# A change to a kernel

A Trainium2 kernel in raw Bass. Each change is traced through the code before it is run; then its result is given, and at the end why.

## The inputs

From the reference program:

~~~python
D_MODEL = 1024
BATCH = 1
SEQ = 256
DEPTH = 2
HEAD_DIM = 64
BLOCK = 128
LRU_WIDTH = D_MODEL // 2
LRU_BLOCKS = 8
LRU_BLOCK = LRU_WIDTH // LRU_BLOCKS
CONV_WIDTH = 4
LRU_C = 8.0
FOX_HEADS = (D_MODEL // 2) // HEAD_DIM
DIL_HEADS = (D_MODEL // 2) // HEAD_DIM
DIL_PATTERN = ((128, 1), (512, 4), (2048, 16))
SWA_Q_HEADS = (D_MODEL // 2) // HEAD_DIM
SWA_KV_HEADS = 2
SWA_WINDOW = 128
MEM_LEN = 256
XA_HEADS = 4
XA_HEAD_DIM = D_MODEL // XA_HEADS
D_FF = 4 * D_MODEL
ROPE_THETA = 10000.0
EPS = 1e-6
N_EVEN = (DEPTH + 1) // 2
N_ODD = DEPTH // 2
FOX_W = FOX_HEADS * HEAD_DIM
DIL_W = DIL_HEADS * HEAD_DIM
SWA_QW = SWA_Q_HEADS * HEAD_DIM
SWA_KW = SWA_KV_HEADS * HEAD_DIM
AB_IN = 2 * LRU_WIDTH + 3 * FOX_W + FOX_HEADS
AB_MIX = LRU_WIDTH + FOX_W
CD_IN = 3 * DIL_W + SWA_QW + 2 * SWA_KW
CD_MIX = DIL_W + SWA_QW
DEPTH_2 = 1
GRID_W = 64
N_Q_HEADS = 8
N_KV_HEADS = 2
ATTN_WIDTH = N_Q_HEADS * HEAD_DIM
KV_WIDTH = N_KV_HEADS * HEAD_DIM
Q_BLOCK = 128
DN_HEADS = 8
def setup_inputs(seed=0):
    out = dict(first_inputs(seed))
    for name, value in second_inputs(seed + 1).items():
        if name != "x":
            out[name + "_2"] = value
    return out
def setup_inputs(seed=0):
    import zlib
    import numpy as np
    out = dict(_drawn_inputs(seed))
    spreads = {}
    factors = {'lru_b_a': 8.0,
     'lru_b_i': 3.425,
     'cd_sink': 8.0,
     'xa_norm': 3.073,
     'b_ada_2': 5.005,
     'norm1_w_2': 3.358,
     'q_norm_w_2': 8.0,
     'k_norm_w_2': 8.0,
     'dn_norm_w_2': 7.719,
     'norm2_w_2': 3.332}
    for name, (base, spread) in spreads.items():
        noise = np.random.default_rng([zlib.crc32(name.encode()), seed]).standard_normal(out[name].shape)
        drawn = base * np.exp(spread * noise) if base else spread * noise
        out[name] = __import__('jax').numpy.asarray(drawn.astype(out[name].dtype))
    for name, factor in factors.items():
        out[name] = (out[name] * factor).astype(out[name].dtype)
    return out
~~~

## The kernel

This version passes the check below. Parts that the changes do not touch are left out, as marked.

~~~python
import math
from contextlib import ExitStack
import numpy as np
import concourse.bass as bass
from concourse import mybir
F32 = mybir.dt.float32
ALU = mybir.AluOpType
ACT = mybir.ActivationFunctionType
AX = mybir.AxisListType
P = 128
S = 256
D = 1024
DC = D // P
# ... lines 14 to 17 left out
NE = 16
CAP = 2 * S // NE
# ... lines 20 to 23 left out
SLOTS = 6
UNIT = DC * 512
NB = 32
COLS = {}
# ... lines 28 to 36 left out
CONS = {}
# ... lines 38 to 44 left out
def constants():
    c = np.zeros((P, NCON), np.float32)
    def put(name, a):
        at, n = CONS[name]
# ... lines 49 to 93 left out
def dense_units(a):
    ada_units = {}
    units = []
# ... lines 97 to 133 left out
def program(nc, a, out, plan):
    ctx = ExitStack()
    with ctx:
        def sb(name, n):
            return ctx.enter_context(nc.sbuf_tensor(name, [P, n], F32))
        def sem(name):
            return ctx.enter_context(nc.semaphore(name))
        ring = sb("ring", SLOTS * UNIT)
        xTt, hTt, side = sb("xT", DC * S), sb("hT", DC * S), sb("side", 2080)
        cols, cons, small_w = sb("cols", NCOL), sb("cons", NCON), sb("small_w", 64 + 256 + 128)
        arena, lru_w_, rtp = sb("arena", 13104), sb("lru_w", 1024), sb("root_pairs", 1024)
        more, rt, rs, sml = sb("more", 1280), sb("root", S), sb("rstd", S), sb("sml", 760)
        pb = ctx.enter_context(nc.psum_tensor("pb", [P, 8, 512], F32))
# ... lines 147 to 153 left out
        def col(name, i=0, n=1):
            at = COLS[name][0] + i
# ... lines 156 to 158 left out
        ident, ones, eps = con("ident"), con("ones"), con("eps")
# ... lines 160 to 162 left out
        w_f, w_ba, w_rt = view(small_w, 0, DC, 8), view(small_w, 64, DC, 32), view(small_w, 320, DC, NE)
        xT, hT, memT = view(xTt, 0, DC, S), view(hTt, 0, DC, S), view(side, 0, DC, S)
# ... lines 165 to 202 left out
        rw = [more[0:NE, S * i:S * (i + 1)] for i in range(4)]
        Ph, Pq = view(arena, 10240, 2, 512), view(side, 1024, 2, 2 * P)
        tg, hg = view(side, 0, 2, S), view(side, 512, 2, S)
        hgT, yq, PGq = view(side, 1536, 2, 2, P), view(arena, 11264, 2, S), view(arena, 11776, 2, S)
# ... lines 207 to 214 left out
        csil, modc, g1s, g2s, wq8, hgt1 = small(8), small(48), small(8), small(8), small(1), small(8)
        beta, gl, gct, ekd = small(2, NE), small(2, NE), small(2, NE), small(2, NE)
        sp_a = [small(2, NE) for _ in range(4)]
        alog = small(NE)
        betaF, betaS = small(2, 4, 2), small(2, 4, 2)
        aff, selc, raff = small(2, NE), small(2, NE), small(2)
        top8, warm, eps2, gg, spare = small(8), small(1), small(1), small(8), small(4)
        units = [(a["w_dense"][u], *size) for u, size in enumerate(plan[0])]
        ada_units = plan[1]
        GATES_AT = plan[2]
        NDENSE = len(units)
        NU = 6
        LSLOT, ASLOT, TSLOT, GSLOT, R0, R1 = ((GATES_AT - SLOTS + i) % SLOTS for i in range(SLOTS))
        slot_of = [u % SLOTS for u in range(GATES_AT)] + [R0, R1, R0, R1, R0, R1, LSLOT, R0]
        d_LT, d_AT, d_TT = (view(ring, i * UNIT, 2, 16, P) for i in (LSLOT, ASLOT, TSLOT))
        def last_in(slot, u):
            before = [v for v in range(u) if slot_of[v] == slot]
            return before[-1] if before else None
        def slot_at(i):
            return (ring, i * UNIT) if i < SLOTS else ((arena, 4096), (arena, 0))[i - SLOTS]
        def slot_ap(u):
            w, nr, ncol = units[u]
            t, at = slot_at(slot_of[u])
            if u >= NDENSE:
                return t[:, at:at + UNIT]
            return t[:, at:at + (nr // P) * ncol].rearrange("p (c n) -> p c n", n=ncol)
        ESLOT = [ASLOT, TSLOT, SLOTS, R1, SLOTS + 1, LSLOT, R0, GSLOT]
        for e in range(NE):
            for j in range(NU):
                units.append((a["w_experts"][NU * e + j], D, 512))
                slot_of.append(ESLOT[(NU * e + j) % len(ESLOT)])
        nth = [slot_of[:u + 1].count(slot_of[u]) for u in range(len(units))]
        sga, sgd = view(ring, GSLOT * UNIT, DC, S), view(ring, GSLOT * UNIT + DC * S, DC, S)
        loaded = [sem(f"slot_loaded{i}") for i in range(SLOTS + 2)]
        filled = [sem(f"bank_filled{i}") for i in range(8)]
        freed = [sem(f"bank_freed{i}") for i in range(8)]
        small_w_in, filler_ready = sem("small_weights_loaded"), sem("filler_rows")
        small_in, late_in, lru_w_in = sem("small_loaded"), sem("constants_loaded"), sem("lru_w_loaded")
        x_in, mem_in, out_sent = sem("x_loaded"), sem("mem_loaded"), sem("out_sent")
        hs_ready = sem("h_scaled")
        vw_ready, vh_ready, vp_ready, v_ready = sem("value_weights_summed"), sem("memory_summed"), sem("value_copied"), sem("values")
        ws_ready, q_copied, q_ready = sem("weights_and_rows_summed"), sem("first_product_copied"), sem("quarters")
        norm_sq, h_ready = sem("norm_squares"), sem("h_ready")
        sum_ready, raw_ready, raw_act = sem("squares_summed"), sem("raw_rows"), sem("raw_rows_scalar")
        mn_ready = sem("mem_normed")
        pads, uc_ready, gin_ready, gth_ready = sem("pads_zeroed"), sem("u_convolved"), sem("gelu_inner"), sem("gelu_tanh")
        hb_ready, ly_ready, la_ready = sem("half_biases"), sem("lru_exponent"), sem("lru_decay")
        lw_ready, lx_ready, lru_out = sem("lru_ratio"), sem("lru_root"), sem("lru_out")
        sp_abs, sp_exp, f_ready = sem("softplus_abs"), sem("softplus_exp"), sem("forget_cumulated")
        rot_ready = sem("rotated")
        mx_ready, p_ready, pn_ready, pt_ready = sem("row_max"), sem("probs_raw"), sem("probs_scaled"), sem("probs_turned")
        hid_ready = sem("mlp_squared")
        c_tanh, c_ready, ada_ready = sem("c_tanh"), sem("c_silu"), sem("modulation_rows_summed")
        cin_ready, cv_ready, cvt_ready, cvs_ready = sem("conv_in"), sem("convolved"), sem("conv_tanh"), sem("conv_silu")
        l2_sq, l2_ready = sem("head_squares"), sem("head_normed")
        ba_th, g_ready, gc_ready, gx_ready = sem("beta_tanh"), sem("log_decay"), sem("cumulated"), sem("decay_rate")
        dd_ready, dec_ready, er_ready = sem("decay_diff"), sem("decay_exp"), sem("decay_row_exp")
        kg_ready, kd_ready, ekd_ready, ekx_ready = sem("decayed_kq"), sem("decayed_k_rows"), sem("tile_decay"), sem("tile_exp")
        dn_ready, dzt_ready = sem("delta_gated"), sem("dz_tanh")
        mg_ready = sem("merged")
# ... lines 275 to 281 stand in the diff
        one_ready, tt_zero, t64_zero, solved = sem("identity"), sem("diagonals_zeroed"), sem("wide_zeroed"), sem("solved")
        inv_ready, s_zero = sem("head_roots_inverted"), sem("states_zeroed")
        blk_d, inv_d, invT_d = (nc.dram_tensor(name, (P, NB * NB), F32).ap() for name in ("blocks", "inverses", "inverses_turned"))
        block = ctx.enter_context(nc.Block())
        fillings = {}
        marks = [0] * 8
        taken = [0] * 8
# ... lines 289 to 292 left out
        for _s, _h in STAGES:
            FIRST_HEAD[_s] = sum(HEADS[s] for s in FIRST_HEAD)
# ... lines 295 to 299 left out
        HALF = (slice(0, 4), slice(4, 8))
        TOK = (slice(0, P), slice(P, S))
        FEAT = (slice(0, S), slice(S, 2 * S))
        product_done, down_unit, value_unit = {}, {}, {}
        def wide_sum(k):
            return wsum[2][:, k, :] if k < 3 else rs[:, :]
# ... lines 306 to 314 left out
        def rows_of(g, n=NB):
            return slice(n * g, n * g + n)
        def copied(eng, *names):
            for name in names:
                b, _, use = fillings[name]
                eng.wait_ge(freed[b], use)
# ... lines 321 to 327 left out
        def half(h):
            return slice(HD * (h % 2), HD * (h % 2) + HD)
        @block.tensor
        def _(pe):
            at, bank, hs = [0], [0], [0]
            def fill(name, b=None):
                if b is None:
                    b = bank[0]
                    bank[0] = (b + 1) % 4
                if taken[b]:
                    pe.wait_ge(freed[b], taken[b])
                taken[b] += 1
                fillings[name] = (b, None, taken[b])
                return pb[:, b, :]
            def mark(ins, name, complete=True, u=None):
                b, _, use = fillings[name]
                marks[b] += 1
                ins.then_inc(filled[b], 1)
                if complete:
                    fillings[name] = (b, marks[b], use)
                if u is not None:
                    unit_read[u] = (b, marks[b])
            def take():
                while at[0] in ada_units:
# ... lines 352 to 358 stand in the diff
            def chunk_wait(signal):
                base = hs[0]
                hs[0] += 8
                return lambda k: pe.wait_ge(signal, base + k + 1)
            def columns(tag, rhs, kc=DC, ready=None, middle=None, banks=(None, None), order=None):
                w, u = take()
                nt = w.shape[2] // P
# ... lines 366 to 411 left out
            def gates(n, part, parts, b=None):
                if part == 0:
# ... lines 414 to 417 left out
                for m in range(2 * DC * part // parts, 2 * DC * (part + 1) // parts):
# ... lines 419 to 421 left out
                if part == parts - 1:
# ... lines 423 to 428 left out
            def project(k, half_=None, first=False, final=False):
                for c in range(DC) if half_ is None else range(4 * half_, 4 * half_ + 4):
                    w, u = proj["w"][c // 4]
                    last = nc.tensor.matmul(proj["banks"][c // 2][:, (c % 2) * S:(c % 2 + 1) * S],
                                            w[:, k, (c % 4) * P:(c % 4 + 1) * P], yT[:, k, :],
                                            start=first and c % 2 == 0, stop=final, skip_group_check=True)
                    if final and c % 2:
                        mark(last, f"{proj['tag']}{c // 4}_{c % 4 // 2}", u=u if c % 4 == 3 else None)
            def between_fox(h, part):
                if h < 4:
                    if h + part == 0:
                        return
                    if part == 0:
                        pe.wait_ge(lru_out, h + 1)
                    project(h, part, first=h == 0)
                elif h < 6:
                    copied(pe, f"o{2 * (h - 4)}")
                    project(h, part)
                elif h + part == 7:
# ... lines 448 to 453 left out
            def between_cd(g, part):
                if g >= 2 and (g + part) % 2 == 1:
                    c = (g - 2) // 2
                    copied(pe, f"o{FIRST_HEAD['dil'] + 2 * c}")
                    project(c, 1 - part, first=c == 0)
            def between_cross(stage, h, part):
                if h and (h > 1 or part):
                    k = 2 * (h - 1) - 1 + part
                    copied(pe, f"o{FIRST_HEAD[stage] + k // 2}")
                    project(k, first=k == 0)
            def paired(items, ready, between, lead, values):
# ... lines 465 to 483 left out
                def turn(item):
                    for e in range(2):
# ... lines 486 to 488 left out
                        for kb, qb in ((0, 0), (0, 1), (1, 1)):
                            c = kb * P + qb * P
                            last = nc.tensor.transpose(ps[:, c:c + P], pr2[:, n % 4, qb, kb * P:(kb + 1) * P], ident)
# ... lines 492 to 528 left out
            def attention(stage, ready, between=None):
# ... lines 530 to 534 left out
                def turn(h):
# ... lines 536 to 538 left out
                    for kb in range(2):
                        for qb in range(2):
                            c = kb * S + qb * P
                            last = nc.tensor.transpose(ps[:, c:c + P], pr[:, n % 2, qb, kb * P:(kb + 1) * P], ident)
# ... lines 543 to 575 left out
            def quad(q):
                return slice(CAP * q, CAP * q + CAP)
            def gate_up(e):
                ps = fill(f"gu{e}", e % 2)
                for m in range(4):
                    w, u = take()
                    w = w.rearrange("p (k q n) -> p k q n", k=2, q=4)
                    for k in range(2):
                        for q in range(4):
                            last = mm(ps[quad(q), :], xe[m // 2][:, 2 * (m % 2) + k, e * CAP:(e + 1) * CAP], w[:, k, q, :],
                                      m == 0 and k == 0, m == 3 and k == 1)
                    mark(last, f"gu{e}", m == 3, u)
            def turn_gates(e):
                pe.wait_ge(PG_ready, e + 1)
                ps = fill(f"pg{e}", 2)
                for t in range(TT):
                    last = nc.tensor.transpose(ps[:, t * P:(t + 1) * P], Pq[:, e % 2, t * P:(t + 1) * P], ident)
                mark(last, f"pg{e}")
            def turn_hidden(e):
                pe.wait_ge(hg_ready, e + 1)
                ps = fill(f"ht{e}", 2)
                for c in range(2):
                    last = nc.tensor.transpose(ps[:, c * P:(c + 1) * P], hg[:, e % 2, c * P:(c + 1) * P], ident)
                mark(last, f"ht{e}")
            def down(e):
                copied(pe, f"ht{e}")
                ps = fill(f"dn{e}", 3)
                for m in range(2):
                    w, u = take()
# ... lines 605 to 623 stand in the diff
            pe.wait_ge(small_in, 32)
            norm("ab")
            ready = chunk_wait(h_ready)
            pe.wait_ge(small_w_in, 16)
            ps = fill("ab_f")
            for k in range(DC):
# ... lines 630 to 653 left out
            def cross(layer):
# ... lines 655 to 657 left out
                for i in range(2):
# ... lines 659 to 668 left out
                    for n, (j, l, r, sums, weights) in enumerate((((0, 0), "11", "11", 0, 0), ((3, 1), "12", "21", 0, 0),
# ... lines 670 to 678 left out
                        for k in range(4):
                            last = nc.tensor.matmul(pv[j[0]][:, FEAT[j[1]]], rows_[l](k), cols_[r](k),
                                                    start=k == 0 and n < 4, stop=k == 3, skip_group_check=True)
# ... lines 682 to 695 left out
                attention(stage, all_copied, lambda h, part: between_cross(stage, h, part))
# ... lines 697 to 706 left out
            def mlp(layer):
# ... lines 708 to 714 left out
                for i in range(8):
# ... lines 716 to 730 left out
                    for n in order:
# ... lines 732 to 734 left out
                        for k in range(4):
                            if side_ == 0 and n < 2 and k % 2 == 0:
                                pe.wait_ge(hid_ready, 16 * layer + 4 * g + 2 * n + k // 2 + 1)
                            last = nc.tensor.matmul(pq[j[0]][:, FEAT[j[1]]], rows_[l](k), cols_[r](k),
                                                    start=g == 0 and k == 0 and n < 4, stop=g == 3 and k == 3,
                                                    skip_group_check=True)
# ... lines 741 to 981 left out
            for b in range(4):
# ... lines 983 to 989 left out
                if b == 1:
                    head_spread("on", range(2), rs[0:16, :], 3, 5)
# ... lines 992 to 1004 left out
            for k in range(DC):
                ready(k)
                for t in range(TT):
                    last = nc.tensor.matmul(ps[:, 16 * t:16 * t + 16], hT[:, k, t * P:(t + 1) * P], w_rt[:, k, :],
                                            start=k == 0 and t == 0, stop=k == DC - 1, skip_group_check=True)
            mark(last, "router")
            for t in range(TT):
                for i in range(2):
                    ps = fill(f"h2_{t}{i}")
                    for c in range(4):
                        last = nc.tensor.transpose(ps[:, c * P:(c + 1) * P], hT[:, 4 * i + c, t * P:(t + 1) * P], ident)
# ... lines 1016 to 1018 left out
            for t in range(TT):
                last = nc.tensor.transpose(ps[0:NE, t * P:(t + 1) * P], aff[:, t, :], ident)
# ... lines 1021 to 1023 left out
            for t in range(TT):
                last = nc.tensor.transpose(ps[:, 16 * t:16 * t + 16], rw[2][:, t * P:(t + 1) * P], ident[0:NE, 0:NE])
# ... lines 1026 to 1036 left out
            gather(0, 1)
            for q in range(4):
                fill(f"sum{q}", 4 + q)
            for e in range(NE):
                turn_gates(e)
                if e % EG == 0:
                    copied(pe, f"xe{e // EG}0", f"xe{e // EG}1")
# ... lines 1044 to 1049 stand in the diff
        def full(eng, name):
# ... lines 1051 to 1056 stand in the diff
            return ps.rearrange("p (a b) -> p a b", a=4)
        @block.sync
        def _(sp):
            def row_blocks(t, d, b):
                return t[64 * d + 16 * b:64 * d + 16 * b + 16, :].rearrange("n (i c) -> i n c", i=NB)
            def store_blocks():
                copied(sp, "kk6", "kk7")
                for d in range(2):
                    for b in range(4):
                        sp.dma_start(row_blocks(blk_d, d, b), d_LT[rows_of(b), d, :, rows_of(b)]).then_inc(blocks_out, 16)
                sp.wait_ge(blocks_out, 128)
                sp.dma_start(s_A[0:HD, :], blk_d[0:HD, :]).then_inc(blocks_in, 16)
                sp.dma_start(s_L[HD:P, :], blk_d[HD:P, :]).then_inc(blocks_in, 16)
            def load_inverses():
                sp.wait_ge(solved, 1)
                sp.dma_start(inv_d, s_R).then_inc(inv_out, 16)
                sp.dma_start(invT_d, s_RT).then_inc(inv_out, 16)
                sp.wait_ge(inv_out, 32)
                for b in range(4):
                    sp.dma_start(Tc[rows_of(b), :, :], row_blocks((inv_d, invT_d)[b % 2], b % 2, b)).then_inc(tc_in, 16)
                sp.wait_ge(tt_zero, 1)
                for d in range(2):
                    for b in range(4):
                        sp.dma_start(d_TT[rows_of(b), d, :, rows_of(b)], row_blocks((invT_d, inv_d)[d], d, b)).then_inc(tt_in, 16)
                sp.wait_ge(t64_zero, 1)
                for b in range(4):
                    sp.dma_start(T64[rows_of(b), :, rows_of(b % 2)], row_blocks((inv_d, invT_d)[b // 2], b // 2, b)).then_inc(t64_in, 16)
            sp.dma_start(xT, a["xT"].rearrange("(c p) t -> p c t", p=P)).then_inc(x_in, 16)
            sp.wait_ge(x_in, 16)
            for u in range(len(units)):
                w, nr, ncol = units[u]
                t, at = slot_at(slot_of[u])
                if u == 2:
                    sp.dma_start(lru_w_[:, :], a["lru_w"]).then_inc(lru_w_in, 16)
                    sp.dma_start(cons[:, EARLY:NCON], a["cons"][:, EARLY:NCON]).then_inc(late_in, 16)
                before = NDENSE - 1 if u == NDENSE + len(ESLOT) - 1 else last_in(slot_of[u], u)
                if u == NDENSE - 2:
                    full(sp, "X6_10")
                    full(sp, "X6_11")
                if u == NDENSE:
                    for name in ("do00", "do01", "do10", "do11"):
                        full(sp, name)
                if u == NDENSE + 2:
                    sp.wait_ge(dn_ready, 2)
                if before in ada_units:
                    sp.wait_ge(ada_ready, ada_units[before] + 1)
                elif before is not None:
# ... lines 1104 to 1118 stand in the diff
            pool.wait_ge(lru_out, 4)
            pool.dma_start(memT, a["memT"].rearrange("(c p) t -> p c t", p=P)).then_inc(mem_in, 16)
            copied(pool, "cd_qc0", "cd_qc1")
            pool.wait_ge(mn_ready, 9)
            for c in range(DC):
                nc.gpsimd.tensor_scalar(raw(c), memT[:, c, :], col("mem_norm1", c), None, ALU.mult).then_inc(mn_ready, 1)
# ... lines 1125 to 1132 left out
            for h in range(8):
# ... lines 1134 to 1137 left out
                for d in range(2):
                    tok = slice(second(d) * P, (second(d) + 1) * P)
# ... lines 1140 to 1142 left out
                for d in range(2):
                    tok = slice(second(d) * P, (second(d) + 1) * P)
# ... lines 1145 to 1151 left out
            for d in range(2):
                ins = nc.gpsimd.tensor_tensor(d_kd[:, d, :, :], ktok[:, d, :].rearrange("p (h x) -> p h x", h=8),
                                              ekd[:, d, 8 * d:8 * d + 8].unsqueeze(2).broadcast_to([P, 8, HD]), ALU.mult)
# ... lines 1155 to 1158 left out
        def _(act):
            def fn(o, i, f, **kw):
                return nc.scalar.activation(o, i, f, **kw)
# ... lines 1162 to 1166 left out
            def copy(name, dst, src=lambda ps: ps, scale=1.0):
                ps, free = full(act, name)
                fn(dst, src(ps), ACT.Copy, scale=scale).then_inc(free, 1)
# ... lines 1170 to 1176 left out
            def pair_squares(tag, gain=None):
                for i in range(4):
                    copied(act, f"{tag}{i // 2}_{i % 2}")
                    if gain is not None:
                        fn(raw(2 * i + 1), xT[:, 2 * i + 1, :], ACT.Copy, scale=gain(2 * i + 1)).then_inc(raw_act, 1)
                    fn(sq[:, 2 * i:2 * i + 2, :], xT[:, 2 * i:2 * i + 2, :], ACT.Square).then_inc(norm_sq, 2)
# ... lines 1183 to 1188 left out
            def shift(at):
                for c in range(DC):
                    shifted[0] += 1
                    act.wait_ge(hs_ready, shifted[0])
                    fn(hT[:, c, :], hT[:, c, :], ACT.Identity, bias=modc[:, at + c:at + c + 1]).then_inc(h_ready, 1)
# ... lines 1194 to 1196 left out
            def gates(n):
                ps, free = full(act, f"sg{n // 2}_{n % 2}")
                dst = (sga, sgd)[n // 4]
                fn(dst[:, 2 * (n % 4):2 * (n % 4) + 2, :], pairs(ps), ACT.Tanh, scale=0.5).then_inc(free, 1)
# ... lines 1201 to 1224 left out
            def attention(stage, out_of, last_copy=None):
                h0, heads, wide = FIRST_HEAD[stage], HEADS[stage], stage in WIDE
                def exps(h):
# ... lines 1228 to 1231 left out
                    for qb in range(2):
                        ins = fn(pr[:, e, qb, :], pairs(ps)[:, qb, :], ACT.Exp, bias=nmx[:, e, qb:qb + 1],
# ... lines 1234 to 1293 left out
            def cross(layer, added):
# ... lines 1295 to 1302 left out
                for i in range(2):
                    b, m = product_done["value", layer, i, 0]
                    act.wait_ge(filled[b], m)
                    fn(vt[:, 0, 512 * i:512 * i + S], pb[:, b, 0:S], ACT.Copy).then_inc(vp_ready, 1)
# ... lines 1307 to 1311 left out
            def mlp(layer):
                pair_squares(f"xo{layer}_", lambda c: col(f"mlp_norm{layer}", c))
                root(f"mlp{layer}")
                for n in range(16):
                    copied(act, f"up{layer}_{n // 2}_{n % 2}")
                    fn(hid[:, 2 * n:2 * n + 2, :], pairs(hrelu[:, n % 2, :]), ACT.Square).then_inc(hid_ready, 1)
                for i in range(2):
# ... lines 1319 to 1323 left out
                    fn(quarters[0], ps[:, FEAT[0]], ACT.Copy).then_inc(q_copied, 1)
                    for c in FINISHED[4 * i:4 * i + 4]:
                        copied(act, f"dn{layer}_{c // 4}_{c % 4}")
                        if layer == 0:
                            fn(raw(c), xT[:, c, :], ACT.Copy, scale=col("cd_norm", c)).then_inc(raw_act, 1)
                            fn(sq[:, c, :], xT[:, c, :], ACT.Square).then_inc(norm_sq, 1)
                        else:
                            fn(sq[:, c, :], xT[:, c, :], ACT.Square)
                            fn(raw(c), xT[:, c, :], ACT.Square, scale=col("final_norm", c)).then_inc(norm_sq, 2)
# ... lines 1333 to 1362 left out
            fn(beta, ps[:, 0:64].rearrange("p (t n) -> p t n", t=2)[:, :, 0:NE], ACT.Tanh, scale=0.5).then_inc(ba_th, 1)
            act.wait_ge(pads, 2)
            for i in range(2):
                copy(f"dk{i}", cp[:, 4 + 2 * i:6 + 2 * i, 2:2 + S], pairs)
            act.wait_ge(sp_abs, 3)
            fn(sp_a[1], sp_a[0], ACT.Exp, scale=-1.0).then_inc(sp_exp, 1)
            fn(alog, col("a_log", 0, NE), ACT.Exp).then_inc(sp_exp, 1)
            silu_tanh(0)
            copy("dq0", cp[:, 0:2, 2:2 + S], pairs)
# ... lines 1372 to 1374 left out
            copy("dq1", cp[:, 2:4, 2:2 + S], pairs)
            copy("aq0", gq[:, 0:2, :], pairs)
# ... lines 1377 to 1380 left out
            copy("aq1", gq[:, 2:4, :], pairs)
# ... lines 1382 to 1393 left out
            for h in range(8):
# ... lines 1395 to 1402 left out
                if h in (1, 3):
                    copy(f"dv{h // 2}", cp[:, 7 + h:9 + h, 2:2 + S], pairs)
                if h in (5, 7):
                    i = h // 2 - 2
                    ps, _ = full(act, f"dz{i}")
                    fn(dzt[:, 2 * i:2 * i + 2, :], pairs(ps), ACT.Tanh, scale=0.5).then_inc(dzt_ready, 1)
# ... lines 1409 to 1435 left out
            for b in range(2):
                for e in range(2):
                    copy(f"do{e}{b}", d_o[half(e), 2 * b:2 * b + 2, :], lambda ps: pairs(ps[half(e), :]))
# ... lines 1439 to 1442 left out
            squares(xT, residual("wo"))
# ... lines 1444 to 1448 left out
            for t in range(TT):
                ins = fn(aff[:, t, :], ps[:, NE * t:NE * t + NE], ACT.Exp, bias=nmx[:, 0, t:t + 1],
# ... lines 1451 to 1455 left out
            copy("xe00", xe[0][:, :, 0:P], fours)
            for e in range(NE):
                copy(f"pg{e}", PGq[:, e % 2, :], lambda ps: ps[:, 0:S])
                ps, _ = full(act, f"gu{e}")
                fn(tg[:, e % 2, :], ps[:, 0:S], ACT.Tanh, scale=0.5).then_inc(eth_ready, 1)
                if e < 6:
# ... lines 1462 to 1468 stand in the diff
            steps = [0]
            def link(ins):
                steps[0] += 1
                ins.then_inc(dve_step, 1)
                dve.wait_ge(dve_step, steps[0])
            def invert(tag):
                copied(dve, f"norm_{tag}")
                link(V.reciprocal(rs[:, :], rt[:, :]))
            def by_rstd(n):
                return rs[:, :].unsqueeze(1).broadcast_to([P, n, S])
            def norm(tag, gain, dst=None, signal=None):
                invert(tag)
                for c in range(DC):
                    V.scalar_tensor_tensor((hT if dst is None else dst)[:, c, :], xT[:, c, :], gain(c), rs[:, :],
                                           ALU.mult, ALU.mult).then_inc(h_ready if signal is None else signal, 1)
            def shifted_norm(tag, gain):
                invert(tag)
                for c in range(DC):
                    V.scalar_tensor_tensor(hT[:, c, :], xT[:, c, :], gain[:, c:c + 1], rs[:, :], ALU.mult, ALU.mult
                                           ).then_inc(hs_ready, 1)
            def add(tag, gain=None):
                for i in range(4):
                    name = f"{tag}{i // 2}_{i % 2}"
                    ps, free = full(dve, name)
                    V.tensor_tensor(xT[:, 2 * i:2 * i + 2, :], xT[:, 2 * i:2 * i + 2, :], pairs(ps), ALU.add).then_inc(free, 1)
                    if gain is not None:
                        copied(dve, name)
                        V.tensor_scalar(raw(2 * i), xT[:, 2 * i, :], gain(2 * i), None, ALU.mult).then_inc(raw_ready, 1)
# ... lines 1497 to 1543 left out
            def attention(stage, between=None):
                h0, heads = FIRST_HEAD[stage], HEADS[stage]
                def row_max(h):
                    n = h0 + h
                    ps, free = full(dve, f"s{n}")
                    V.tensor_reduce(nmx[:, n % 2, :], pairs(ps), AX.X, ALU.max, negate=True).then_inc(mx_ready, 1)
# ... lines 1550 to 1627 left out
            for c in range(DC):
                V.scalar_tensor_tensor(raw(c), memT[:, c, :], col("mem_norm0", c), rs[:, :], ALU.mult, ALU.mult).then_inc(mn_ready, 1)
# ... lines 1630 to 1641 left out
            def prepare_values(layer, i):
# ... lines 1643 to 1653 left out
                dve.wait_ge(loaded[slot_of[u]], 16 * nth[u])
# ... lines 1655 to 1693 left out
            def weigh_modulation(i, k):
                u = [v for v in ada_units if ada_units[v] == i][0]
                w, acc = slot_ap(u)[:, k, :], ada_acc[:, i % 4, :]
                if k == 0:
                    if i == 0:
                        dve.wait_ge(c_ready, 1)
                    dve.wait_ge(loaded[slot_of[u]], 16 * nth[u])
# ... lines 1701 to 1707 left out
            def modulated(i):
                ps, free = full(dve, f"ada{i}")
                V.tensor_tensor(modc[:, 4 * i:4 * i + 4], ps[:, 0:4], col("b_ada", 4 * i, 4), ALU.add).then_inc(free, 1)
            def mlp(layer):
# ... lines 1712 to 1741 left out
                for at, c in enumerate(FINISHED):
# ... lines 1743 to 1747 left out
                    V.tensor_tensor(xT[:, c, :], xT[:, c, :], ps[:, 0:S], ALU.add).then_inc(free, 1)
# ... lines 1749 to 1753 left out
            def prepare(layer, i):
# ... lines 1755 to 1767 left out
                dve.wait_ge(loaded[slot_of[u]], 16 * nth[u])
# ... lines 1769 to 1805 left out
            def add_both(at):
                c = FINISHED[at]
                dve.wait_ge(norm_sq, 8 * NORMS.index("final") + 2 * at + 2)
# ... lines 1809 to 1814 left out
            def add_square(at):
                c = FINISHED[at]
                dve.wait_ge(norm_sq, 8 * NORMS.index("cd") + at + 1)
# ... lines 1818 to 1822 left out
            def rotate(name, z, dst, cs, sn, ta, tb):
# ... lines 1824 to 1826 left out
                V.tensor_tensor(tb, pairs(ps), both(sn), ALU.mult).then_inc(free, 1)
# ... lines 1828 to 1848 left out
            for c in range(DC):
                V.scalar_tensor_tensor(hT[:, c, :], xT[:, c, :], gg[:, c:c + 1], rs[:, :], ALU.mult, ALU.mult).then_inc(hs_ready, 1)
# ... lines 1851 to 1901 left out
            for r in (2, 3, 0, 1):
                ps, free = full(dve, f"l2{r}")
                z = cv[:, 2 * r:2 * r + 2, :]
                V.scalar_tensor_tensor(z, z, 0.0625 if r < 2 else 0.5, pairs(ps), ALU.mult, ALU.mult).then_inc(free, 1)
# ... lines 1906 to 1937 left out
            for r in range(3):
                ps, free = full(dve, f"qn{r}")
                z = PAIRS[r]
                V.scalar_tensor_tensor(z, z, wq8 if r < 2 else col("k_norm"), pairs(ps), ALU.mult, ALU.mult).then_inc(free, 1)
# ... lines 1942 to 1947 left out
            lower, result = (v.rearrange("p (a b) -> p a b", a=NB) for v in (s_L, s_R))
# ... lines 1949 to 1986 left out
            def by_beta(v, e):
                return v[:, e, :, :].rearrange("p c d -> p (c d)").unsqueeze(2).broadcast_to([P, 8, HD])
# ... lines 1989 to 2001 left out
            V.scalar_tensor_tensor(g2s, modc[:, 32:40], 1.0, col("norm2", 0, 8), ALU.add, ALU.mult)
            link(V.tensor_scalar(hgt1, modc[:, 16:24], 0.5, None, ALU.mult))
            head_inverse("on", rs[0:16, :], rt[0:16, :])
            for r in range(2):
                ps, free = full(dve, f"on{r}")
                o = d_o[:, 2 * r:2 * r + 2, :]
                V.scalar_tensor_tensor(o, o, col("dn_norm"), pairs(ps), ALU.mult, ALU.mult).then_inc(free, 1)
# ... lines 2009 to 2011 left out
            for tag, dst in (("au", sga), ("du", sgd)):
                for b in range(4):
# ... lines 2014 to 2017 left out
                    V.scalar_tensor_tensor(z, z, 1.0, pairs(ps), ALU.add, ALU.mult).then_inc(free, 1)
# ... lines 2019 to 2021 left out
            for i in range(4):
                ps, free = full(dve, f"wo{i // 2}_{i % 2}")
                for j in range(2):
                    c = 2 * i + j
                    ins = V.scalar_tensor_tensor(xT[:, c, :], ps[:, j * S:(j + 1) * S], hgt1[:, c:c + 1], xT[:, c, :],
# ... lines 2027 to 2038 left out
            V.tensor_copy(rw[0], ps[0:NE, 0:S]).then_inc(free, 1)
            copied(dve, "affT")
            for r in range(CAP // 8):
                now = rw[0] if r == 0 else rw[1]
                link(V.max(top8[0:NE, :], now))
                link(V.match_replace(rw[1], top8[0:NE, :], now, -1.0))
# ... lines 2045 to 2051 left out
            def by_slot(v):
                return v.unsqueeze(2).broadcast_to([P, NE, CAP])
            for t in range(TT):
                ins = V.tensor_tensor(Ph[:, t, :].rearrange("p (e r) -> p e r", e=NE),
                                      con("slot").unsqueeze(1).broadcast_to([P, NE, CAP]), by_slot(selc[:, t, :]), ALU.is_equal)
            ins.then_inc(P_ready, 1)
            dve.wait_ge(P_ready, 1)
            def gated(e):
                V.tensor_tensor(Pq[:, e % 2, :].rearrange("p (t q r) -> p t q r", t=TT, q=4),
                                Ph[:, :, e * CAP:(e + 1) * CAP].unsqueeze(2).broadcast_to([P, TT, 4, CAP]),
                                aff[:, :, e:e + 1].unsqueeze(3).broadcast_to([P, TT, 4, CAP]), ALU.mult).then_inc(PG_ready, 1)
# ... lines 2063 to 2066 left out
            for e in range(NE):
                dve.wait_ge(eth_ready, e + 1)
                ps, free = full(dve, f"gu{e}")
                V.scalar_tensor_tensor(tg[:, e % 2, :], tg[:, e % 2, :], 1.0, ps[:, 0:S], ALU.add, ALU.mult).then_inc(eg_ready, 1)
                dve.wait_ge(eg_ready, e + 1)
                V.scalar_tensor_tensor(hg[:, e % 2, :], tg[:, e % 2, :], 0.5, ps[:, S:2 * S],
                                       ALU.mult, ALU.mult).then_inc(hg_ready, 1)
                dve.wait_ge(hg_ready, e + 1)
# ... lines 2075 to 2087 stand in the diff
    a = {k: np.asarray(v) for k, v in inputs.items()}
    def as_cols(v):
        return v.reshape(-1, P).T
    def spread(v):
        return np.broadcast_to(v.reshape(1, -1), (P, v.size))
    packed = {
        "ab_norm": as_cols(a["ab_norm"]), "cd_norm": as_cols(a["cd_norm"]),
# ... lines 2095 to 2115 left out
    arrays = {
        "xT": np.ascontiguousarray(a["x"][0].T), "memT": np.ascontiguousarray(a["mem"][0].T),
# ... lines 2118 to 2124 left out
    up = np.stack([a["w_gate_2"][0], a["w_up_2"][0]], axis=1).reshape(NE, 2, 4, 2, P, 4, S)
    arrays["w_experts"] = np.concatenate([
        up.transpose(0, 2, 4, 3, 5, 1, 6).reshape(NE, 4, P, UNIT),
        a["w_down_2"][0].reshape(NE, 2, 4, P, D).transpose(0, 1, 3, 2, 4).reshape(NE, 2, P, UNIT)],
        axis=1).reshape(NE * 6, P, UNIT)
# ... lines 2130 to 2134 left out
    units, ada_units, gates_at = dense_units(weights)
    arrays["w_dense"] = np.zeros((len(units), P, UNIT), np.float32)
    for u, (w, r0, nr, c0, ncol) in enumerate(units):
        part = w[r0:r0 + nr, c0:c0 + ncol].reshape(nr // P, P, ncol).transpose(1, 0, 2)
        arrays["w_dense"][u, :, :nr // P * ncol] = part.reshape(P, -1)
    plan = ([(nr, ncol) for _, _, nr, _, ncol in units], ada_units, gates_at)
# ... lines 2141 to 2147 left out
~~~

## The check

Each version is built for the chip and then run in the instruction-level simulator with its race detector on. The run must end, and the outputs must be finite and agree with the reference within bounds. A version can fail by a data race, a semaphore race, a deadlock, NaN or inf, wrong values, a read of memory that it has not written, or a refusal by the build. The simulator fills memory that was never written with NaN and refuses most reads of bytes that still belong to an earlier tile.

## Change 1, to the kernel above

~~~diff
--- before.py
+++ after.py
@@ -275,7 +275,8 @@
         rt_mx, rt_e, aff_ready = sem("router_max"), sem("router_exp"), sem("affinity")
         sel_ready, P_ready, PG_ready = sem("selection"), sem("one_hot"), sem("one_hot_gated")
         eth_ready, eg_ready, hg_ready = sem("expert_tanh"), sem("expert_gate"), sem("expert_hidden")
-        fin_out = sem("result_chunks")
+        fin_dve, fin_act = sem("result_chunks_vector"), sem("result_chunks_scalar")
+        last_part = sem("last_unit_parts_loaded")
         dve_step, act_step = sem("dve_step"), sem("act_step")
         blocks_out, blocks_in, inv_out = sem("blocks_stored"), sem("blocks_loaded"), sem("inverses_stored")
         tc_in, tt_in, t64_in = sem("small_inverses_loaded"), sem("diagonals_loaded"), sem("wide_inverses_loaded")
@@ -352,7 +353,8 @@
                     at[0] += 1
                 u = at[0]
                 at[0] += 1
-                pe.wait_ge(loaded[slot_of[u]], 16 * nth[u])
+                if u < len(units) - 1:
+                    pe.wait_ge(loaded[slot_of[u]], 16 * nth[u])
                 return slot_ap(u), u
             def mm(o, l, r, st, sp):
                 return nc.tensor.matmul(o, l, r, start=st, stop=sp)
@@ -605,19 +607,31 @@
                     w = w.rearrange("p (f q n) -> p f q n", f=4, q=4)
                     for i in range(4):
                         f = 4 * m + i
+                        if u == len(units) - 1:
+                            pe.wait_ge(last_part, 16 * (i + 1))
                         for q in range(4):
                             last = mm(ps[quad(q), 0:S], hgT[:, e % 2, f % 2, (f // 2) * CAP:(f // 2 + 1) * CAP], w[:, i, q, :],
                                       f == 0, f == 7)
                     mark(last, f"dn{e}", m == 1, u)
             def combine(e):
                 copied(pe, f"dn{e}", f"pg{e}")
-                for c in range(2):
-                    for q in range(4):
+                for q in range(4):
+                    for c in range(2):
                         last = nc.tensor.matmul(pb[:, 4 + q, c * S:(c + 1) * S], yq[quad(q), e % 2, c * P:(c + 1) * P],
-                                                PGq[quad(q), e % 2, :], start=e == 0 and c == 0, stop=e == NE - 1,
-                                                skip_group_check=True)
-                        if e == NE - 1 and c == 1:
-                            mark(last, f"sum{q}")
+                                                PGq[quad(q), e % 2, :], start=False, stop=e == NE - 1, skip_group_check=True)
+                    if e == NE - 1:
+                        mark(last, f"sum{q}")
+            def begin_sums():
+                ps = fill("gt2_rows", 3)
+                for q in range(4):
+                    for c in range(2):
+                        last = mm(ps[quad(q), c * P:(c + 1) * P], modc[:, 40 + 2 * q + c:41 + 2 * q + c].broadcast_to([P, CAP]), ident,
+                                  True, True)
+                mark(last, "gt2_rows")
+                for q in range(4):
+                    for c in range(2):
+                        nc.tensor.matmul(pb[:, 4 + q, c * S:(c + 1) * S], ident, xT[:, 2 * q + c, :], start=c == 0, stop=False,
+                                         skip_group_check=True)
             pe.wait_ge(filler_ready, 1)
             for i in range(24):
                 nc.tensor.matmul(pb[:, 3, 0:P], epsm, epsm, start=True, stop=True)
@@ -1044,6 +1058,8 @@
                 gate_up(e)
                 if e < 6:
                     gather(1 + e // 2, e % 2, 2)
+                if e == 0:
+                    begin_sums()
                 turn_hidden(e)
                 down(e)
                 combine(e)
@@ -1051,6 +1067,8 @@
             b, m, _ = fillings[name]
             eng.wait_ge(filled[b], m)
             return pb[:, b, :], freed[b]
+        def result(i):
+            return out.rearrange("(c p) t -> p c t", p=P)[:, 2 * i:2 * i + 2, :]
         def pairs(ps):
             return ps.rearrange("p (a b) -> p a b", a=2)
         def fours(ps):
@@ -1104,15 +1122,19 @@
                     b, m = unit_read[before]
                     sp.wait_ge(filled[b], m)
                 n = nr // P * ncol
-                sp.dma_start(t[:, at:at + n], w[:, 0:n]).then_inc(loaded[slot_of[u]], 16)
+                if u < len(units) - 1:
+                    sp.dma_start(t[:, at:at + n], w[:, 0:n]).then_inc(loaded[slot_of[u]], 16)
+                else:
+                    for i in range(4):
+                        part = slice(i * UNIT // 4, (i + 1) * UNIT // 4)
+                        sp.dma_start(t[:, at:at + UNIT][:, part], w[:, part]).then_inc(last_part, 16)
                 if u == GATES_AT + 1:
                     store_blocks()
                 if u == GATES_AT + 4:
                     load_inverses()
-            for c in range(4):
-                sp.wait_ge(fin_out, c + 1)
-                sp.dma_start(out.rearrange("(c p) t -> p c t", p=P)[:, 2 * c:2 * c + 2, :],
-                             xT[:, 2 * c:2 * c + 2, :]).then_inc(out_sent, 16)
+            for i in (0, 2):
+                sp.wait_ge(fin_dve, i // 2 + 1)
+                sp.dma_start(result(i), xT[:, 2 * i:2 * i + 2, :]).then_inc(out_sent, 16)
             sp.wait_ge(out_sent, 64)
         @block.gpsimd
         def _(pool):
@@ -1462,7 +1484,13 @@
                     g, i = 1 + e // 2, e % 2
                     copy(f"xe{g}{i}", xe[i][:, :, g * P:(g + 1) * P], fours)
                 copy(f"ht{e}", hgT[:, e % 2, :, :], lambda ps: ps[:, 0:S].rearrange("p (c n) -> p c n", c=2))
-                copy(f"dn{e}", yq[:, e % 2, :], lambda ps: ps[:, 0:S])
+                if e == 0:
+                    copy("gt2_rows", rs[:, :], lambda ps: ps[:, 0:S])
+            for i in (1, 3):
+                ps, _ = full(act, f"sum{i}")
+                fn(xT[:, 2 * i:2 * i + 2, :], pairs(ps), ACT.Copy).then_inc(fin_act, 1)
+                act.wait_ge(fin_act, i // 2 + 1)
+                act.dma_start(result(i), xT[:, 2 * i:2 * i + 2, :]).then_inc(out_sent, 16)
         @block.vector
         def _(dve):
             V = nc.vector
@@ -2075,13 +2103,13 @@
                 V.nop().then_inc(free, 1)
                 if e + 2 < NE:
                     gated(e + 2)
-            for i in range(4):
+                if e == 0:
+                    copied(dve, "gt2_rows")
+                ps, free = full(dve, f"dn{e}")
+                V.tensor_tensor(yq[:, e % 2, :], ps[:, 0:S], rs[:, :], ALU.mult).then_inc(free, 1)
+            for i in (0, 2):
                 ps, _ = full(dve, f"sum{i}")
-                for j in range(2):
-                    c = 2 * i + j
-                    ins = V.scalar_tensor_tensor(xT[:, c, :], ps[:, j * S:(j + 1) * S], modc[:, 40 + c:41 + c], xT[:, c, :],
-                                                 ALU.mult, ALU.add)
-                ins.then_inc(fin_out, 1)
+                V.tensor_copy(xT[:, 2 * i:2 * i + 2, :], pairs(ps)).then_inc(fin_dve, 1)
 def kernel(**inputs):
     import concourse.bacc as bacc
     from concourse.bass_utils import run_bass_kernel_spmd
~~~

### Trace

1. Hunks in order.
   - Semaphores: `fin_out` is replaced by `fin_dve` and `fin_act`; `last_part` is added.
   - `take()`: the wait on `loaded` is skipped for the last unit.
   - `down`: waits on `last_part` at 16*(i+1).
   - `combine`: loops swapped, `start=False`, mark per q.
   - `begin_sums`: new; bank 3 gets `gt2_rows`, banks 4 to 7 get xT through `ident`. It is called at e == 0 before `turn_hidden`.
   - `result(i)`: new output view.
   - Sync queue: the last unit is loaded by four DMAs, and two result DMAs remain there.
   - ScalarE: the copy of `dn{e}` goes; `gt2_rows` is copied to `rs`; sums 1 and 3 and their DMAs are added.
   - VectorE: `yq` = dn * `rs`; sums 0 and 2 are plain copies.

2. Final counts. VectorE increments `fin_dve` for i=0 and 2, and sync waits 1 then 2. ScalarE increments `fin_act` for i=1 and 3, and waits 1 then 2 before its own DMAs. `out_sent` receives 4 x 16 = 64 from two queues, and its only wait is `sp.wait_ge(out_sent, 64)`, the total. The name `result` is rebound inside the vector function (`lower, result = ...`), but that binding is local there and the printed vector code never calls the view. These counts close.

3. Does the gate reach the right channels? `ps[quad(q), c*P:(c+1)*P]` is lhsT.T @ ident with lhsT = modc column 40+2q+c broadcast to 32 columns. Row r, column n therefore gets modc[n, 40+2q+c]. The down output at quad(q), column c*128+n is channel 256q+128c+n, which is feature chunk 2q+c, partition n. The old code multiplied chunk c = 2i+j by `modc[:, 40+c]`, so the scale matches. `rs` has 256 columns and all four quadrants are written. For c=1, `start=True` clears bits, not data, so the c=0 columns stay.

4. Do the sums keep xT? In bank 4+q, c=0 has `start=True`, clearing the bank's bits, and writes columns 0..255. At c=1 the bits of columns 256..511 are clear, so the product overwrites. After that every bit is set, and `combine(0)` with `start=False` adds onto xT. e=1..15 add as well; e=15 has stop=True and marks `sum{q}` after c=1. The Trainium skill's page on PSUM states this overwrite-or-add rule. Different row tiles (quad q) write different banks 4+q. Within one q both products use the same row tile, so no row-tile collision arises from the loop order.

5. Bank 3 in the first trip. Let `gt2_rows` have use U; dn0 then has U+1 and dn1 has U+2. PE: gate_up(0), gather, `gt2_rows`, turn_hidden(0), then `down(0)` waits for freed[3] >= U. ScalarE: pg0, tanh of gu0, xe10, ht0, then the `gt2_rows` copy, which gives U. VectorE: hg(0), gated(2), waits U through `copied`, then waits dn0 and frees U+1. Does this loop? turn_hidden(0) needs hg(0), which VectorE issues before its wait; ScalarE's ht0 copy needs only that transpose. No cycle. Each refill of the bank waits for the preceding free, so the engines' increments to freed[3] are sequenced.

6. Middle trip e=7. VectorE waits dn7 after gated(9). PE reaches down(7) once ScalarE has copied ht7, which needs hg(7), already issued. combine(7) then waits for VectorE's free. `yq[:, 1]` was last read by combine(5), which precedes down(7) on PE, and matmuls complete in program order; the dn7 mark covers it. At e=15 there is no gated call, and dn15, combine and the sums follow. The removed ScalarE dn wait protected nothing that the pg and ht fills do not: `PGq[:, e%2]` is rewritten only after pg{e}, later on PE than combine(e-2).

7. Who owns `rs`, `modc` and xT? `rs` was read by the norm producing hT; PE's router products consumed hT before `gt2_rows`, so the ScalarE overwrite follows. xT is final after the wo residual, upstream of the same hT. modc 40..47 come from `modulated(10)` and `(11)`, whose free increments gate later fills; the call sites are left out. The final writes to xT follow the sum marks, hence the PE reads. Operands: one PSUM input for the VectorE multiply, fp32 throughout, and ScalarE issues ordinary DMAs. The stride-0 stationary operand is [P, 32]; the Trainium skill does not forbid it.

8. The last unit. It is expert index 95, 95 % 8 = 7, so GSLOT. UNIT = 4096 and each part is 1024 columns; `"p (f q n)"` with f=4, n=256 gives 1024 per f, so part i is w[:, i]. No other reader takes it, and PE reads part i after `last_part` >= 16*(i+1). The bytes match the layout.

9. Does 16 mean that part 0 has landed? Sync executes, with nothing between the four trips, `sp.dma_start(...part...).then_inc(last_part, 16)`. All four can be in flight together. PE's `pe.wait_ge(last_part, 16 * (i + 1))` has targets 16, 32, 48, 64. Per the Trainium skill's page on DMA, each of up to 16 engines posts its own +1, completion is not FIFO per issuing engine, and two in-flight DMAs on one semaphore can pass a wait for 16(k+1) early. Example: part 0 has posted 12 and part 1 has posted 4; the value is 16 and four engines' shares of part 0 have not landed. The same holds for 32 and 48; only 64 is unambiguous.

10. Does another line close that? Before the first part, sync waits for the previous reader of GSLOT, which orders only the overwrite. There is no wait between parts. Elsewhere the printed code avoids this shape: `blocks_out` is waited at 128 for eight DMAs, `inv_out` at 32 for two, and each `loaded` slot has its next DMA behind the last read of the slot. Here three waits sit at intermediate totals of concurrent increments. PE may also be late enough that all have arrived, but no wait requires it.

11. Weighing. The arithmetic, banks and trip order hold. The exposed fault is `last_part`: waits at 16, 32 and 48 can be met by increments from different DMAs. It would be reported as a semaphore race, with the stale read of the part as its consequence. The remaining doubt is whether the detector treats DMAs of one queue as ordered. The forecast is a semaphore race.

Verdict before the run: it fails with a semaphore race (chance of passing: 35 in 100).

### Result

The version failed with a semaphore race.

~~~text
SemaphoreRace: PE (I-5996) waits for semaphore $199 last_unit_parts_loaded >= 16, which can be met by SP (I-6432) (incremented it to 16) and also by SP (I-6435) (incremented it to 64): on hardware the wait may pass after either.
~~~

## Trying a fix

Step 9 found this fault. The message's PE wait for $199 `last_unit_parts_loaded` >= 16 is its part 0 wait; SP's I-6432 reaches 16 and I-6435 reaches 64, over the four unseparated DMAs. Each part needs its own semaphore, so the split load stays concurrent.

~~~diff
--- before.py
+++ after.py
@@ -277,5 +277,5 @@
         eth_ready, eg_ready, hg_ready = sem("expert_tanh"), sem("expert_gate"), sem("expert_hidden")
         fin_dve, fin_act = sem("result_chunks_vector"), sem("result_chunks_scalar")
-        last_part = sem("last_unit_parts_loaded")
+        last_part = [sem(f"last_unit_part_loaded{i}") for i in range(4)]
         dve_step, act_step = sem("dve_step"), sem("act_step")
         blocks_out, blocks_in, inv_out = sem("blocks_stored"), sem("blocks_loaded"), sem("inverses_stored")
@@ -609,5 +609,5 @@
                         f = 4 * m + i
                         if u == len(units) - 1:
-                            pe.wait_ge(last_part, 16 * (i + 1))
+                            pe.wait_ge(last_part[i], 16)
                         for q in range(4):
                             last = mm(ps[quad(q), 0:S], hgT[:, e % 2, f % 2, (f // 2) * CAP:(f // 2 + 1) * CAP], w[:, i, q, :],
@@ -1128,5 +1128,5 @@
                     for i in range(4):
                         part = slice(i * UNIT // 4, (i + 1) * UNIT // 4)
-                        sp.dma_start(t[:, at:at + UNIT][:, part], w[:, part]).then_inc(last_part, 16)
+                        sp.dma_start(t[:, at:at + UNIT][:, part], w[:, part]).then_inc(last_part[i], 16)
                 if u == GATES_AT + 1:
                     store_blocks()
~~~

Each `last_part[i]` now receives one increment of 16 from one DMA, and PE waits for exactly that count before it reads part i, so no other DMA can meet the wait. Three more semaphores are allocated; with the number $199 and few names after it, 256 should likely suffice. The remaining risk is a second fault in the new handling of `rs`, `xT` or bank 3 that the first report hid, though the trace finds those orders closed. Chance of passing: 83 in 100.

The patched version passed the check.

The run confirms that one semaphore for each part clears the report, and the check found no second fault behind it; the patched version was not run on a chip. The patch cures the fault: each wait counts one DMA's full 16. It adds no order between the four DMAs and keeps the whole change, at the price of three more semaphores.

## Why change 1 failed

The Trainium skill's page on DMA decides the case: DMAs in flight on one semaphore can together fill a wait early. Before the change the last unit was one DMA on `loaded`, issued behind the slot's last read and waited at its full count.

The hazard exists on a chip too: that page reports stale partitions on trn2. Here `down(15)` could read the slot's former weights (not run).

The trace in hindsight. The forecast was right, for the right cause. Steps 9 and 10 decided it, and both hold.

The doubt in step 11, whether DMAs of one queue count as ordered, is settled: both DMAs of the message are SP instructions, and the checker lets either meet the wait. The patched version keeps the new `combine`, `begin_sums`, `rs` and result stores, so the check found no fault there. Step 7 rested partly on left-out lines, for the call sites of `modulated` and the readers of `rs`.

To carry over. When several DMAs, such as the parts of one split load, increment one semaphore while in flight together, check whether any wait sits at an intermediate total of it. Issue order on one queue does not make such a total mean that the earlier part has landed.
